# A change to a kernel

A Trainium2 kernel in raw Bass for eight cores. Each change is traced through the code before it is run; then its result is given, and at the end why.

## The inputs

From the reference program:

~~~python
D_MODEL = 1024
BATCH = 1
SEQ = 16384
DEPTH = 1
DEC_BATCH = 8
DEC_SEQ = 32
PAST_LEN = 4096
CHUNK = 64
MIX_WIDTH = D_MODEL
CONV_WIDTH = MIX_WIDTH // 2
CONV_HEADS = 8
CONV_K = 3
CONV_HIST = CONV_K - 1
POOL_WIDTH = MIX_WIDTH - CONV_WIDTH
POOL_WINDOWS = (2, 4, 8, 16)
POOL_GROUPS = len(POOL_WINDOWS)
POOL_GROUP = POOL_WIDTH // POOL_GROUPS
POOL_HIST = max(POOL_WINDOWS) - 1
IN_COLS = 3 * CONV_WIDTH + POOL_WIDTH
D_FF = 4 * D_MODEL
PLE_DIM = 256
EPS = 1e-6
kernel_name = "hybrid_conv_pool_streaming_encoder_step"
def setup_inputs(seed: int = 0) -> dict:
    key = jax.random.key(seed)
    ks = jax.random.split(key, 24)
    f32 = jnp.float32
    nrm = lambda k, s, sc: jax.random.normal(k, s, f32) * sc
    gain = lambda k, s: 1.0 + 0.05 * jax.random.normal(k, s, f32)
    return {
        "x_prompt": nrm(ks[0], (BATCH, SEQ, D_MODEL), 1.0),
        "x_sample": nrm(ks[1], (DEC_BATCH, DEC_SEQ, D_MODEL), 1.0),
        "state_conv": nrm(ks[2], (DEPTH, DEC_BATCH, CONV_HIST, CONV_WIDTH), 1.0),
        "state_pool": nrm(ks[3], (DEPTH, DEC_BATCH, POOL_HIST, POOL_WIDTH), 1.0),
        "p_prompt": nrm(ks[4], (DEPTH, BATCH, SEQ, PLE_DIM), 1.0),
        "p_sample": nrm(ks[5], (DEPTH, DEC_BATCH, DEC_SEQ, PLE_DIM), 1.0),
        "g_mix": gain(ks[6], (DEPTH, D_MODEL)),
        "w_in": nrm(ks[7], (DEPTH, D_MODEL, IN_COLS), D_MODEL ** -0.5),
        "w_conv": nrm(ks[8], (DEPTH, CONV_K, CONV_WIDTH), CONV_K ** -0.5),
        "w_pool": nrm(ks[9], (DEPTH, POOL_GROUPS, POOL_GROUP, POOL_GROUP), POOL_GROUP ** -0.5),
        "pool_scale": gain(ks[10], (DEPTH, POOL_WIDTH)),
        "w_out": nrm(ks[11], (DEPTH, MIX_WIDTH, D_MODEL), MIX_WIDTH ** -0.5),
        "g_mlp": gain(ks[12], (DEPTH, D_MODEL)),
        "w_up": nrm(ks[13], (DEPTH, D_MODEL, D_FF), D_MODEL ** -0.5),
        "w_down": nrm(ks[14], (DEPTH, D_FF, D_MODEL), D_FF ** -0.5),
        "g_ple": gain(ks[15], (DEPTH, D_MODEL)),
        "w_ple": nrm(ks[16], (DEPTH, PLE_DIM, D_MODEL), PLE_DIM ** -0.5),
        "w_ple_gate": nrm(ks[17], (DEPTH, D_MODEL, D_MODEL), D_MODEL ** -0.5),
        "g_final": gain(ks[18], (D_MODEL,)),
    }
~~~

## The kernel

This version passes the check below. Parts that the changes do not touch are left out, as marked.

~~~python
import contextlib
import numpy as np
import concourse.bass as bass
import concourse.mybir as mybir
from concourse.bass_utils import run_bass_kernel_spmd
F32 = mybir.dt.float32
BF16 = mybir.dt.bfloat16
AF = mybir.ActivationFunctionType
ALU = mybir.AluOpType
NCORES = 8
D = 1024
KD = 8
NPT = 2048
NSAMP = 32
NTOK = NPT + NSAMP
NHALO = 16
NT = 5
TS = (416, 416, 416, 416, 416)
OFF = tuple(sum(TS[:t]) for t in range(NT + 1))
assert OFF[NT] == NTOK
TW0 = TS[0] + NHALO
TM = max(TS)
L = NT - 1
LASTP = TS[L] - NSAMP
DFF = 4096
NB = 8
FB = DFF // NB
NI4 = D // 256
EPS = 1e-6
WINDOWS = (2, 4, 8, 16)
ARENA_BYTES = 212736
ZORDER = [("u", 0), ("u", 1), ("u", 2), ("u", 3), ("v", 0), ("v", 1), ("c", 0), ("c", 1), ("b", 0), ("b", 1),
          ("v", 2), ("v", 3), ("c", 2), ("c", 3), ("b", 2), ("b", 3)]
ZBASE = {"b": 0, "c": 512, "v": 1024, "u": 1536}
CHUNK_COLS = tuple(ZBASE[kind] + 128 * c for kind, c in ZORDER[::2])
NCST = 16 + 64 + 68 + 32
TREE_ON_POOL = (
# ... lines 38 to 43 left out
TREE_S_ON_POOL = {(0, 0), (2, 0), (2, 1), (2, 2), (3, 0), (3, 1), (3, 2), (3, 3)}
MS = (352, 352, 344, 344, 344, 344)
NM = len(MS)
MO = tuple(sum(MS[:m]) for m in range(NM + 1))
MM = max(MS)
PAIRS = NM // 2
assert MO[NM] == NTOK
NORMS = ((0, 0), (1, 0), (2, 0), (3, 0), (4, 0), (0, 1), (1, 1), (2, 1), (3, 1), (4, 1), (5, 1),
         (0, 2), (1, 2), (0, 3), (1, 3), (2, 2), (3, 2), (2, 3), (4, 2), (5, 2), (3, 3), (4, 3))
NI = {tg: m for m, tg in enumerate(NORMS)}
SECOND = {(5, 2), (4, 3)}
BEFORE = {m: max(i for i in range(m) if (NORMS[i] in SECOND) == (tg in SECOND)) if tg not in ((0, 0), (5, 2)) else 0 for tg, m in NI.items()}
GATES_IN = ((), (0, 1), (2,))
GATES_AT = 14
LM = NM - 1
UPS = [(p, c, h) for p in range(PAIRS) for ss in ([(0, 1), *((q,) for q in range(2, 8))] if p == 0 else [(q,) for q in range(8)])
       for h in range(2) for q in ss for c in range(4 * q, 4 * q + 4)]
UI = {u: i for i, u in enumerate(UPS)}
UPP = len(UPS) // PAIRS
M1, M2, M6, M5, M7, M3, M4 = range(7)
DORD = [(i, j) for i in range(D // 256) for j in range(7)]
DORD.remove((1, M1))
DORD.insert(2, (1, M1))
DI = {ij: n for n, ij in enumerate(DORD)}
XDONE = 28 * PAIRS
class Seen:
    def __init__(self, h):
        self.h, self.top = h, {}
    def wait_ge(self, sem, n):
        if self.top.get(sem, 0) < n:
            self.top[sem] = n
            self.h.wait_ge(sem, n)
class Bump:
    def __init__(self, base, limit):
        self.p = base
        self.limit = limit
    def take(self, nbytes):
        nbytes = (nbytes + 31) // 32 * 32
        o = self.p
        self.p += nbytes
        assert self.p <= self.limit, ("SBUF arena overflow", self.p, self.limit)
        return o
class Ctx:
    pass
def build_program():
    nc = bass.Bass("TRN2", target_bir_lowering=False)
    stack = contextlib.ExitStack()
    def din(name, shape):
        return nc.dram_tensor(name, list(shape), F32, kind="ExternalInput").ap()
    def dout(name, shape):
        return nc.dram_tensor(name, list(shape), F32, kind="ExternalOutput").ap()
    def sem(name):
        return stack.enter_context(nc.semaphore(name))
# ... lines 97 to 105 left out
    arena = stack.enter_context(nc.sbuf_tensor("arena", [128, ARENA_BYTES // 4], F32))
    PS = [stack.enter_context(nc.psum_tensor("ps%d" % i, [128, 512], F32)) for i in range(8)]
    ACCB = 6
    def vf32(off, n):
        return arena[:, off // 4: off // 4 + n]
    def vbf(off, n):
        return arena[:, off // 4: off // 4 + n // 2].bitcast(BF16)
    per = Bump(0, ARENA_BYTES)
    W = [TW0] + list(TS[1:])
    X = vf32(per.take(KD * (NHALO + NTOK) * 4), KD * (NHALO + NTOK)).rearrange("p (k n) -> p k n", k=KD)
# ... lines 116 to 120 left out
    ones = vf32(per.take(512), 128)
    epsb = vf32(per.take(64), 16)
    RT = [vf32(per.take(TW0 * 4), TW0) for _ in range(4)]
    RM = [vf32(per.take(MM * 4), MM) for _ in range(4)]
# ... lines 125 to 127 left out
    RING = [vbf(win_o + 8192 * q, 4096) for q in range(4)]
    BT = 2 * 16 * MM
    T_o = per.take(6656 + 2 * KD * TW0)
    HA_o = (T_o + 6656, T_o)
    HZ = [vbf(HA_o[i], KD * W[i]).rearrange("p (k n) -> p k n", k=KD) for i in range(2)]
    SQ_o = per.take(KD * TM * 4)
    TMP = [vf32(per.take(MM * 4), MM) for _ in range(6)]
    assert per.p >= T_o + 3 * BT
    U_o = per.p
    def hm(m):
        return vbf(T_o + m % 2 * 2 * KD * MM, KD * MS[m]).rearrange("p (k n) -> p k n", k=KD)
    r = Bump(U_o, ARENA_BYTES)
    mix1_o = r.take(2 * KD * TM)
    CP, CS = Ctx(), Ctx()
    def piece(k, size, dt=4):
        o = r.take(k * size * dt)
        return (vf32(o, k * size) if dt == 4 else vbf(o, k * size)).rearrange("p (k n) -> p k n", k=k)
    CP.n, CS.n = TM, NSAMP
    CP.dT = piece(4, TM, 2)
    wpl = vbf(r.take(1024), 512).rearrange("p (g n) -> p g n", g=4)
    r.p = max(r.p, U_o + BT)
    CP.S, CP.vS, CP.acc, CP.U, CP.hcv = piece(2, TM + 15), piece(2, TM + 2), piece(2, TM), piece(4, TM + 15), piece(4, TM + 2)
    n = NSAMP
    CS.S, CS.vS, CS.U, CS.hcv, CS.acc, CS.dT = piece(2, n + 15), piece(2, n + 2), piece(4, n + 15), piece(4, n + 2), piece(2, n), piece(4, n, 2)
    for i, c in enumerate((CP, CS)):
        c.so = vf32(so_o[i], 68).rearrange("p (c n) -> p c n", c=4)
    mix0_o = r.take(2 * KD * TM)
    MIX = [vbf(o, KD * TM).rearrange("p (k n) -> p k n", k=KD) for o in (mix0_o, mix1_o)]
    wout = vbf(r.take(16384), 8192).rearrange("p (h k n) -> p h k n", h=2, k=KD)
# ... lines 157 to 159 left out
    NS = [vbf(N_o + 4096 * i, 2048).rearrange("p (k n) -> p k n", k=16) for i in range(2)]
    wple = vbf(q.take(4096), 2048).rearrange("p (k n) -> p k n", k=2)
    PT = [vbf(q.take(4 * MM), 2 * MM).rearrange("p (k n) -> p k n", k=2) for _ in range(2)]
    R3 = [vf32(q.take(MM * 4), MM) for _ in range(2)]
    FH = [F_o[key] + 16 * MM for key in ((0, 0), (1, 0), (0, 1), (1, 1))]
    WG = [[vbf(o, 2048).rearrange("p (c k n) -> p c k n", c=2, k=KD) for o in os_] for os_ in (FH, [win_o + 4096 * i for i in range(4)])]
    TMG = [vf32(o + 4096, MM) for o in FH]
    def units(off, p):
        return vbf(off, 16 * MS[2 * p]).rearrange("p (k n) -> p k n", k=16)
    def FB_(p, par, half):
        return units(F_o[par, half], p)
    def TB(p, j):
        return FB_(p, 0, 1) if j == 3 else units(T_o + BT * {2: 0, 1: 1, 4: 2}[j], p)
    g = Bump(U_o, U_o + 4 * BT)
    HG = [vbf(o, KD * MM).rearrange("p (k n) -> p k n", k=KD) for o in (N_o, SQ_o, N_o, T_o, T_o + 2 * KD * MM, N_o)]
    SQA = vf32(SQ_o, KD * TM)
    SQ = SQA[:, 0:7 * TW0].rearrange("p (k n) -> p k n", k=7)
    SQB = vf32(g.take(KD * TM * 4), KD * TM)
    PT.append(vbf(g.take(4 * MM), 2 * MM).rearrange("p (k n) -> p k n", k=2))
    TMG_LAST = [vf32(g.take(MM * 4), MM) for _ in range(6)]
    def xt_(t, full=False):
        return X[:, :, 0 if full and t == 0 else NHALO + OFF[t]:NHALO + OFF[t] + TS[t]]
    def xs(t, k, full=False):
        return xt_(t, full)[:, k, :]
    def xm(m, k):
        return X[:, k, NHALO + MO[m]:NHALO + MO[m] + MS[m]]
    def xm4(m, half):
        return X[:, 4 * half:4 * half + 4, NHALO + MO[m]:NHALO + MO[m] + MS[m]]
    def width(t, g):
        return MS[t] if g else W[t]
    def tmg(m, d):
        b = TMG if m <= GATES_IN[2][-1] else TMG_LAST
        return b[(8 * m + d) % len(b)][:, 0:MS[m]], len(b)
    def scale_at(t, g):
        if g == 0:
            return RT[2 * (t % 2)]
        if g == 1:
            return RM[t % 4]
        if g == 2:
            return RT[t % 4]
        return R3[t % 2]
    def hg(m):
        return HG[m][:, :, 0:MS[m]]
    def sq_at(t, g):
        return SQB if (t, g) in SECOND else SQA
    cst_in, wpl_in, ple_in = sem("cst_in"), sem("wpl_in"), sem("ple_in")
    gate_in = [sem("gate_in%d" % i) for i in range(4)]
# ... lines 207 to 214 left out
    z_mm = {kind: sem("z_mm_" + kind) for kind in "uvcb"}
    pm_mm, o_mm, n_mm, u_mm, d_mm, g_mm = (sem(s + "_mm") for s in ("pm", "o", "n", "u", "d", "g"))
    sq0, sq0v, sq0a = sem("sq0"), sem("sq0v"), sem("sq0a")
    sq, nadd, nsum = sem("sq"), [sem("nadd0"), sem("nadd1")], sem("nsum")
    ln, scale, scale2 = sem("ln"), sem("scale"), sem("scale2")
    xg = [sem("xg%d" % t) for t in range(NT)]
    z_ev = {kind: sem("z_ev_" + kind) for kind in "uvcb"}
    tree, diff, fix, tap0, taps, acc, keep_u, keep_c, pm_ev = (
        sem(s) for s in ("tree", "diff", "fix", "tap0", "taps", "acc", "keep_u", "keep_c", "pm_ev"))
    z_ev_s = {kind: sem("zs_ev_" + kind) for kind in "uvcb"}
    tree_s, diff_s, tap0_s, taps_s, acc_s = (sem(s + "_s") for s in ("tree", "diff", "tap0", "taps", "acc"))
    so_done, so_done_s = sem("so_done"), sem("so_done_s")
    o_ev = sem("o_ev")
    h_done, relu, f_done, d_ev = sem("h_done"), sem("relu"), sem("f_done"), sem("d_ev")
    t_sum = [None] + [sem("t_sum%d" % j) for j in range(1, 5)]
    s_sum = [None] + [sem("s_sum%d" % j) for j in range(1, 5)]
    gh_done, g_sig, g_mul, x_ev = sem("gh_done"), sem("g_sig"), sem("g_mul"), sem("x_ev")
    y_sc, y_done = sem("y_sc"), sem("y_done")
    fsq, fsqp, fsqd, exp_table, fin_ps, fin_sb = (sem(s) for s in ("fsq", "fsqp", "fsqd", "exp_table", "fin_ps", "fin_sb"))
    yv, yp, ya = sem("yv"), sem("yp"), sem("ya")
    ya_4, sb_4, yp_4 = sem("ya_4"), sem("sb_4"), sem("yp_4")
    BANK = {}
    def nth(p, i, j):
        return 28 * p + DI[i, j] + 1
    def tree_at(c, k):
        return c * (c + 1) // 2 + k
    def taken(kind, t, c):
        return [(z_ev[kind], 4 * t + c + 1)] + ([(z_ev_s[kind], c + 1)] if t == L else [])
    def tensor(h):
        pe = Seen(h)
        busy, kept, rot = [[] for _ in range(8)], {ACCB, ACCB + 1}, [0]
        def bank(name, evicted):
            while rot[0] % 8 in kept:
                rot[0] += 1
            b = rot[0] % 8
            rot[0] += 1
            for s, n in busy[b]:
                pe.wait_ge(s, n)
            busy[b] = evicted
            BANK[name] = b
            return PS[b]
        def z(t, i):
            kind, c = ZORDER[i]
            ps = bank(("z", t, kind, c), taken(kind, t, c))
            pe.wait_ge(win_in[i // 2], 16)
            for k in range(KD):
                pe.wait_ge(xg[t], k + 1 if (t, i) == (0, 0) else KD)
                m = h.matmul(ps[:, 0:W[t]], lhsT=win[:, i // 2, k, i % 2 * 128:i % 2 * 128 + 128], rhs=HZ[t % 2][:, k, 0:W[t]],
                             start=(k == 0), stop=(k == 7))
            m.then_inc(z_mm[kind], 1)
        def pm(t, c):
            ps = bank(("pm", t, c), [(pm_ev, 4 * t + c + 1)])
            pe.wait_ge(wpl_in, 16)
            pe.wait_ge(diff, 4 * t + c + 1)
            if t == 0:
                pe.wait_ge(fix, 2 * c + 2)
            n = LASTP if t == L else TS[t]
            m = h.matmul(ps[:, 0:n], lhsT=wpl[:, c, :], rhs=CP.dT[:, c, 0:n], start=True, stop=True)
            if t == L:
                pe.wait_ge(diff_s, c + 1)
                m = h.matmul(ps[:, LASTP:TS[t]], lhsT=wpl[:, c, :], rhs=CS.dT[:, c, :], start=True, stop=True)
            m.then_inc(pm_mm, 1)
        def o(t, d):
            ps = bank(("o", t, d), [(o_ev, 8 * t + d + 1)])
            pe.wait_ge(wout_in[d // 4], 16)
            pe.wait_ge(pm_ev, 4 * t + 4)
            pe.wait_ge(z_ev["b"], 4 * t + 4)
            if t == L:
                pe.wait_ge(z_ev_s["b"], 4)
            for i, k in enumerate((4, 5, 6, 7, 0, 1, 2, 3)):
                m = h.matmul(ps[:, 0:TS[t]], lhsT=wout[:, d // 4, k, (d % 4) * 128:(d % 4) * 128 + 128], rhs=MIX[t % 2][:, k, 0:TS[t]],
                             start=(i == 0), stop=(i == 7))
            m.then_inc(o_mm, 1)
        def total(t, g):
            m, n = NI[t, g], width(t, g)
            ps = bank(("n", t, g), [(y_done, 8 * t + 8)] if g == 3 else [(gh_done, KD * (t + 1))] if g == 2 and t >= 4 else [(ln, m + 1)])
            pe.wait_ge(ones_set, 1)
            pe.wait_ge(nsum, m)
            h.matmul(ps[:, 0:n], lhsT=ones, rhs=scale_at(t, g)[:, 0:n], start=True, stop=True).then_inc(n_mm, 1)
        def up(u):
            p, c, half = UPS[u]
            m, n = 2 * p + half, 16 * p + c // 4
            ps = bank(("u", u), [(relu, u + 1)])
            pe.wait_ge(ring_in[n % 4], 16 * (n // 4 + 1))
            w = RING[n % 4].rearrange("p (k n) -> p k n", k=KD)
            for k in range(KD):
                pe.wait_ge(h_done, KD * m + k + 1)
                mm = h.matmul(ps[:, 0:MS[m]], lhsT=w[:, k, c % 4 * 128:c % 4 * 128 + 128], rhs=hm(m)[:, k, :], start=(k == 0), stop=(k == 7))
            mm.then_inc(u_mm, 1)
        def product(p, i, j):
# ... lines 305 to 313 left out
            if j == M1:
                pe.wait_ge(ring_in[ev % 4], 16 * (ev // 4 + 1))
                w, f = wa[:, :, 0:128], FB_(p, 0, 0)
            elif j == M2:
                pe.wait_ge(ring_in[(ev + 1) % 4], 16 * (ev // 4 + 1))
                w, f = wb[:, :, 0:128], FB_(p, 1, 0)
            elif j == M6:
                pe.wait_ge(s_sum[2], 4 * p + i + 1)
                w, f = NS[1], TB(p, 2)
            elif j == M5:
                pe.wait_ge(s_sum[1], 4 * p + i + 1)
                w, f = wa[:, :, 128:256], TB(p, 1)
            elif j == M7:
                pe.wait_ge(s_sum[3], 4 * p + i + 1)
                w, f = NS[0], TB(p, 3)
            elif j == M3:
                pe.wait_ge(s_sum[4], 4 * p + i + 1)
                pe.wait_ge(f_done, UPP * (p + 1))
# ... lines 332 to 334 left out
            for k in range(16):
                if j in (M1, M2):
                    pe.wait_ge(f_done, UI[p, 2 * k + (j == M2), 0] + 1)
                elif j != M3:
                    pe.wait_ge(t_sum[{M6: 2, M5: 1, M7: 3, M4: 4}[j]], 4 * p + k // 4 + 1)
                mm = h.matmul(ps[:, 0:n], lhsT=w[:, k, :], rhs=f[:, k, :], start=(first and k == 0), stop=(k == 15), skip_group_check=not first)
            mm.then_inc(d_mm, 1)
        def embed(m, d):
            ps = bank(("e", m, d), [(x_ev if m == LM and d >= 6 else g_mul, 8 * m + d + 1)])
            pe.wait_ge(ple_in, 16)
            pe.wait_ge(p_in[m], 16)
            for k in range(2):
                h.matmul(ps[:, 0:MS[m]], lhsT=wple[:, k, d * 128:(d + 1) * 128], rhs=PT[2 if m == LM else m % 2][:, k, 0:MS[m]], start=(k == 0), stop=(k == 1))
        def gate(m, d):
            embed(m, d)
            ps = bank(("g", m, d), [(g_sig, 8 * m + d + 1)])
            at = [p for p in range(PAIRS) if m in GATES_IN[p]]
            pe.wait_ge(gate_in[d // 2], 16 * (at[0] if at else PAIRS))
            w = WG[0 if at else 1][d // 2]
            for k in range(KD):
                pe.wait_ge(gh_done, KD * m + k + 1)
                mm = h.matmul(ps[:, 0:MS[m]], lhsT=w[:, d % 2, k, :], rhs=hg(m)[:, k, :], start=(k == 0), stop=(k == 7))
            mm.then_inc(g_mm, 1)
        def quarter(ps, q):
            a = (0, 2, 4, 6)[q]
            pe.wait_ge(ones_set, 1)
            pe.wait_ge(sq0a, q + 1)
            m = h.matmul(ps[:, 0:TW0], lhsT=ones, rhs=SQ[:, a, :], start=(q == 0), stop=(q == 3))
            if q == 3:
                m.then_inc(n_mm, 1)
        def warm(k, times):
            pe.wait_ge(xg[0], k + 1)
            for _ in range(times):
                h.matmul(PS[ACCB + 1][:, 0:TS[0]], lhsT=HZ[0][:, k, 0:128], rhs=HZ[0][:, k, 0:TS[0]], start=True, stop=True)
        ps = bank(("n", 0, 0), [(ln, 1)])
# ... lines 370 to 434 left out
                product(p, i, j)
        for m in (3, 4, 5):
            for d in range(KD):
                gate(m, d)
                if (m, d) in ((3, 3), (4, 3)):
                    total(m + 1, 2)
                    kept.add(BANK["n", m + 1, 2])
                if m >= 4 and d == 1:
                    kept.discard(BANK["n", m, 2])
                if m == 5 and d == 7:
                    kept.discard(BANK["n", 3, 3])
                if m >= 4 and d == 6:
                    total(m - 1, 3)
                    kept.add(BANK["n", m - 1, 3])
        ps = bank(("n", LM, 3), [])
        for k in range(KD):
            if k in (0, 1, 2, 6):
                pe.wait_ge(fsq, (1, 2, 3, 0, 0, 0, 4)[k])
            elif k == 7:
                pe.wait_ge(fsqd, 1)
            else:
                pe.wait_ge(fsqp, k - 2)
            m = h.matmul(ps[:, 0:MS[LM]], lhsT=ones, rhs=SQA[:, k * TM:k * TM + MS[LM]], start=(k == 0), stop=(k == 7))
        m.then_inc(n_mm, 1)
    def adder(e, h, t, g, half, part):
        m, n, sqs = NI[t, g], width(t, g), sq_at(t, g)
        base = 4 * half * TM
        if part < 2:
            w = (2 * n, n)[part]
            e.wait_ge(sq, 2 * m - 1 + half)
            e.wait_ge(nadd[half], 2 * (m - 1) + part)
            h.tensor_tensor(out=sqs[:, base:base + w], in0=sqs[:, base:base + w], in1=sqs[:, base + w:base + 2 * w], op=ALU.add).then_inc(nadd[half], 1)
            return
        e.wait_ge(nadd[0], 2 * m)
        e.wait_ge(nadd[1], 2 * m)
        if g == 0 and t >= 2:
            e.wait_ge(acc, 4 * (t - 1))
        if g == 1 and t >= 4:
            e.wait_ge(h_done, KD * (t - 3))
        if g == 2:
            e.wait_ge(z_ev["b"], 4 * NT)
            e.wait_ge(z_ev_s["b"], 4)
            e.wait_ge(gh_done, KD * (t - 3) if t >= 4 else 0)
        if g == 3 and t < 2:
            e.wait_ge(o_mm, 8 * NT)
        if g == 3 and t >= 2:
            e.wait_ge(scale, NI[t - 2, 3] + 1)
        h.tensor_tensor(out=scale_at(t, g)[:, 0:n], in0=sqs[:, 0:n], in1=sqs[:, 4 * TM:4 * TM + n], op=ALU.add).then_inc(nsum, 1)
    def tree_add(e, h, t, c, k, sample=False):
        C, done, dif, uev = (CS, tree_s, diff_s, z_ev_s["u"]) if sample else (CP, tree, diff, z_ev["u"])
# ... lines 485 to 499 left out
    def vector(h):
        v = Seen(h)
        def ev(t, kind, c, sample=False):
            C, N = (CS, NSAMP) if sample else (CP, LASTP if t == L else TS[t])
# ... lines 504 to 511 left out
            if kind == "u":
# ... lines 513 to 515 left out
                i = h.tensor_tensor(out=C.U[:, c, 15 - lead:15 + N], in0=src, in1=rt[:, z0 - lead:z0 + N], op=ALU.mult)
            elif kind == "v":
                v.wait_ge(scale2, t + 1)
                v.wait_ge(done["c"], (0 if sample else 4 * t) + c - 1)
                i = h.tensor_tensor(out=C.vS[:, slot, 2 - lead:2 + N], in0=src, in1=r2[:, z0 - lead:z0 + N], op=ALU.mult)
            elif kind == "c":
                v.wait_ge(done["v"], (0 if sample else 4 * t) + c + 1)
                if t and not sample:
# ... lines 524 to 530 left out
        def dif(t, c, sample=False):
            C, n = (CS, NSAMP) if sample else (CP, LASTP if t == L else TS[t])
            v.wait_ge(tree_s if sample else tree, (0 if sample else 10 * t) + tree_at(c, c) + 1)
            if t and not sample:
                v.wait_ge(pm_mm, 4 * (t - 1) + c + 1)
            h.scalar_tensor_tensor(out=C.dT[:, c, 0:n], in0=C.S[:, c % 2, 15:15 + n], scalar=1.0 / WINDOWS[c], in1=C.U[:, c, 15:15 + n],
                                   op0=ALU.mult, op1=ALU.subtract).then_inc(diff_s if sample else diff, 1)
# ... lines 538 to 552 left out
        def add(t, c, k, sample=False):
            if (c, k) not in (TREE_S_ON_POOL if sample else TREE_ON_POOL[t]):
                tree_add(v, h, t, c, k, sample)
        def o_add(t, d):
            v.wait_ge(o_mm, 8 * t + d + 1)
            h.tensor_tensor(out=xs(t, d), in0=xs(t, d), in1=PS[BANK["o", t, d]][:, 0:TS[t]], op=ALU.add).then_inc(o_ev, 1)
        def state_out(C, n, which, done):
            v.wait_ge(z_ev_s["c"] if C is CS else z_ev["c"], 4 if C is CS else 4 * NT)
            h.tensor_copy(out=C.so[:, :, 0:2], in_=C.hcv[:, :, n:n + 2]).then_inc(done, 1)
        def state_out2(C, n, done):
            v.wait_ge(z_ev_s["u"] if C is CS else z_ev["u"], 4 if C is CS else 4 * NT)
            v.wait_ge(done, 1)
            h.tensor_copy(out=C.so[:, :, 2:17], in_=C.U[:, :, n:n + 15]).then_inc(done, 1)
        def xh(m, k):
            p = m // 2
            v.wait_ge(scale, NI[m, 1] + 1)
            v.wait_ge(o_ev, 8 * (m if p == 0 else 3 if p == 1 else 4) + (8 if p else k + 1))
            if p == 0:
                v.wait_ge(z_mm["b"], 4 * (L + m))
            else:
                v.wait_ge(d_mm, nth(p - 1, NI4 - 1, M6))
            h.scalar_tensor_tensor(out=hm(m)[:, k, :], in0=xm(m, k), scalar=gcol[:, 1, k:k + 1], in1=RM[m % 4][:, 0:MS[m]],
                                   op0=ALU.mult, op1=ALU.mult).then_inc(h_done, 1)
        def up_relu(u):
            n = MS[2 * UPS[u][0]]
            v.wait_ge(u_mm, u + 1)
            v.wait_ge(f_done, u - 5)
            h.tensor_scalar_max(out=TMP[u % 6][:, 0:n], in0=PS[BANK["u", u]][:, 0:n], scalar1=0.0).then_inc(relu, 1)
        def hidden_sum(p, j, q):
# ... lines 582 to 589 left out
            else:
                v.wait_ge(t_sum[2], 4 * p + q + 1)
                v.wait_ge(nsum, NI[((5, 1), (1, 3), (2, 3))[p]])
                a, b = FB_(p, 1, 1) if j == 1 else FB_(p, 1, 0), TB(p, 2)
            h.tensor_tensor(out=TB(p, j)[:, ks, :], in0=a[:, ks, :], in1=b[:, ks, :], op=ALU.add if j == 2 else ALU.subtract).then_inc(t_sum[j], 1)
# ... lines 595 to 621 left out
        def d_add(p, i, j):
            n = MS[2 * p]
            v.wait_ge(d_mm, nth(p, i, j))
            v.wait_ge(o_ev, 8 * NT)
            if j in (M2, M7, M3):
                v.wait_ge(d_ev, nth(p, i, {M2: M1, M7: M5, M3: M6}[j]))
            x = xm(2 * p + (j in (M6, M5, M7, M3)), 2 * i + (j in (M5, M7, M4)))
            ps = PS[BANK[{M2: "a", M5: "c", M3: "c"}.get(j, "b"), p, i]][:, 0:n]
            h.tensor_tensor(out=x, in0=x, in1=ps, op=ALU.add).then_inc(d_ev, 1)
        def gh(m, k):
            v.wait_ge(scale, NI[m, 2] + 1)
            v.wait_ge(d_ev, 28 * (m // 2 + 1))
            v.wait_ge(d_mm, nth(m // 2, NI4 - 1, M7) if m < 3 else nth(PAIRS - 1, NI4 - 1, M6 if m < 5 else M7))
            h.scalar_tensor_tensor(out=hg(m)[:, k, :], in0=xm(m, k), scalar=gcol[:, 2, k:k + 1], in1=(PS[BANK["n", m, 2]] if m >= 4 else scale_at(m, 2))[:, 0:MS[m]],
                                   op0=ALU.mult, op1=ALU.mult).then_inc(gh_done, 1)
        def g_prod(m, d):
            v.wait_ge(g_sig, 8 * m + d + 1)
            ps, sig = PS[BANK["e", m, d]][:, 0:MS[m]], tmg(m, d)[0]
            h.tensor_tensor(out=ps if m == LM and d >= 6 else sig, in0=ps, in1=sig, op=ALU.mult).then_inc(g_mul, 1)
        def y(m, k):
            v.wait_ge(scale, NI[m, 3] + 1)
            h.scalar_tensor_tensor(out=xm(m, k), in0=xm(m, k), scalar=gcol[:, 3, k:k + 1], in1=PS[BANK["n", m, 3]][:, 0:MS[m]],
                                   op0=ALU.mult, op1=ALU.mult).then_inc(y_done, 1)
        h.memset(epsb, EPS).then_inc(eps_set, 1)
        h.memset(ones, 1.0 / D).then_inc(ones_set, 1)
        v.wait_ge(cst_in, 16)
        h.tensor_copy(out=CS.U[:, :, 0:15], in_=sthist[:, :, 2:17]).then_inc(hist_set, 1)
# ... lines 649 to 877 left out
        for p in range(PAIRS):
            for u in range(8 if p == 0 else 0, UPP):
                up_relu(UPP * p + u)
                if GATES_IN[p]:
                    m, two = 2 * p - 2, len(GATES_IN[p]) == 2
                    if 9 <= u < 13 or (two and 17 <= u < 21):
                        for k in range(2):
                            gh(m + (u >= 17), 2 * (u - (17 if u >= 17 else 9)) + k)
                    if u in (2, 6):
                        adder(v, h, m + (u == 6), 2, 0, 0)
                        adder(v, h, m + (u == 6), 2, 0, 1)
                    if u in (3, 7):
                        adder(v, h, m + (u == 7), 2, 1, 0)
                        adder(v, h, m + (u == 7), 2, 1, 1)
                        adder(v, h, m + (u == 7), 2, 0, 2)
                    g = u - GATES_AT - 1
                    if 0 <= g < 8 * len(GATES_IN[p]):
                        g_prod(m + g // 8, g % 8)
                    if u == 34 or (two and u == 39):
                        adder(v, h, m + (u == 39), 3, 0, 0)
                        adder(v, h, m + (u == 39), 3, 0, 1)
                    if u == 35 or (two and u == 40):
                        adder(v, h, m + (u == 40), 3, 1, 0)
                        adder(v, h, m + (u == 40), 3, 1, 1)
                        adder(v, h, m + (u == 40), 3, 0, 2)
                    if 40 < u < 45 or (two and 45 <= u < 49):
                        for k in range(2):
# ... lines 905 to 917 left out
            for i, j in DORD:
# ... lines 919 to 941 left out
                if i == NI4 - 1 and j in (M6, M5, M7, M3, M4):
                    for q in {M6: range(3), M5: range(3, 7), M7: range(7, 10), M3: range(10, 13), M4: range(13, 16)}[j]:
                        if last_pair:
                            if q < 8:
                                gh(3, q)
                        else:
                            xh(2 * p + 2 + q // 8, q % 8)
        for half, part in ((0, 0), (0, 1), (1, 0), (1, 1), (0, 2)):
            adder(v, h, 4, 2, half, part)
        for d in range(KD):
            g_prod(3, d)
            if d >= 3 and d < 7:
                gh(4, 2 * d - 6)
                gh(4, 2 * d - 5)
            if d == 6:
                adder(v, h, 5, 2, 0, 0)
                adder(v, h, 5, 2, 0, 1)
        adder(v, h, 5, 2, 1, 0)
        adder(v, h, 5, 2, 1, 1)
        adder(v, h, 5, 2, 0, 2)
        for d in range(KD):
            g_prod(4, d)
            if d >= 5:
                for k in {5: (0, 1), 6: (2, 3, 4), 7: (5, 6, 7)}[d]:
                    gh(5, k)
        for d in range(KD):
            y(3, d)
            g_prod(5, d)
        n = MS[LM]
        for d in (6, 7):
            v.wait_ge(g_mul, 8 * LM + d + 1)
            v.wait_ge(x_ev, 8 * LM + d)
            h.tensor_tensor(out=xm(LM, d), in0=xm(LM, d), in1=PS[BANK["e", LM, d]][:, 0:n], op=ALU.add).then_inc(x_ev, 1)
        v.wait_ge(x_ev, 8 * NM)
        v.wait_ge(nsum, NI[3, 3])
        v.wait_ge(n_mm, NI[3, 3] + 1)
        h.tensor_tensor(out=SQA[:, 7 * TM:7 * TM + n], in0=xm(LM, 7), in1=xm(LM, 7), op=ALU.mult).then_inc(fsqd, 1)
        for k in range(5):
            y(LM - 1, k)
        for k in (0, 2, 4, 6, 7):
            v.wait_ge(fin_ps, 1)
            v.wait_ge(fsq, 4)
            v.wait_ge(fsqp, 3)
            h.scalar_tensor_tensor(out=xm(LM, k), in0=xm(LM, k), scalar=gcol[:, 3, k:k + 1], in1=PS[BANK["n", LM, 3]][:, 0:n],
                                   op0=ALU.mult, op1=ALU.mult).then_inc(yv, 1)
# ... lines 987 to 1003 left out
    def scalar(h):
        a = Seen(h)
        def times_g(t, k):
            if t:
                a.wait_ge(x_in[t][k // 4], 16)
            else:
                a.wait_ge(x0_in[k // 2], 16)
            if t >= 2:
                a.wait_ge(z_mm["b"], 4 * (t - 1))
            a.wait_ge(cst_in, 16)
            h.activation(out=HZ[t % 2][:, k, 0:W[t]], in_=xs(t, k, True), func=AF.Copy, scale=gcol[:, 0, k:k + 1]).then_inc(xg[t], 1)
        def squares(t, g, half):
            m, n = NI[t, g], width(t, g)
            if g == 0:
                a.wait_ge(x_in[t][half], 16)
            elif g == 1:
                a.wait_ge(o_ev, 8 * (0, 1, 2, 3, 4, 4)[t] + 4 * half + 4)
            elif g == 2:
                a.wait_ge(d_ev, 28 * (t // 2 + 1))
                a.wait_ge(d_mm, 28 * (t // 2 + 1))
            else:
                a.wait_ge(x_ev, 8 * t + 4 * half + 4)
                a.wait_ge(g_mm, 8 * (GATES_IN[t // 2 + 1][-1] + 1) if t < 3 else 0)
            a.wait_ge(nsum, BEFORE[m])
            if m == 1:
                a.wait_ge(n_mm, 1)
            out = sq_at(t, g)[:, 4 * half * TM:4 * half * TM + 4 * n].rearrange("p (k n) -> p k n", k=4)
            h.activation(out=out, in_=xm4(t, half) if g else xt_(t, True)[:, 4 * half:4 * half + 4, :], func=AF.Square).then_inc(sq, 1)
        def root(t, g):
            m, n = NI[t, g], width(t, g)
            dst, ps = scale_at(t, g)[:, 0:n], PS[BANK["n", t, g]][:, 0:n]
            a.wait_ge(eps_set, 1)
            a.wait_ge(n_mm, m + 1)
            h.activation(out=dst, in_=ps, func=AF.Ln, bias=epsb[:, 0:1]).then_inc(ln, 1)
            a.wait_ge(ln, m + 1)
            h.activation(out=ps if g == 3 or (g == 2 and t >= 4) else dst, in_=dst, func=AF.Exp, scale=-0.5).then_inc(scale, 1)
            if g == 0:
                a.wait_ge(scale, m + 1)
                if t >= 2:
                    a.wait_ge(z_ev["v"], 4 * (t - 1))
                h.activation(out=RT[2 * (t % 2) + 1][:, 0:n], in_=dst, func=AF.Square).then_inc(scale2, 1)
        def roll_u(t, c):
            a.wait_ge(diff, 4 * t + c + 1)
            if t == 0:
                a.wait_ge(fix, 2 * c + 2)
            h.copy(out=CP.U[:, c, 0:15], in_=CP.U[:, c, TS[t]:TS[t] + 15]).then_inc(keep_u, 1)
        def roll_c(t, c):
            a.wait_ge(taps, 2 * (4 * t + c) + 2)
            h.copy(out=CP.hcv[:, c, 0:2], in_=CP.hcv[:, c, TS[t]:TS[t] + 2]).then_inc(keep_c, 1)
# ... lines 1053 to 1066 left out
        def pool_mix(t, c):
            a.wait_ge(pm_mm, 4 * t + c + 1)
            a.wait_ge(o_mm, 8 * (t - 1))
            h.activation(out=MIX[t % 2][:, 4 + c, 0:TS[t]], in_=PS[BANK["pm", t, c]][:, 0:TS[t]], func=AF.Copy,
                         scale=ccol[:, 12 + c:13 + c]).then_inc(pm_ev, 1)
        def hidden(u):
# ... lines 1073 to 1080 left out
            if GATES_IN[p] and c >= 16:
                a.wait_ge(g_mm, 8 * (GATES_IN[p][-1] + 1))
                a.wait_ge(x_ev, 8 * (GATES_IN[p][-1] + 1))
            h.activation(out=FB_(p, c % 2, half)[:, c // 2, :], in_=TMP[u % 6][:, 0:n], func=AF.Square).then_inc(f_done, 1)
        def sigmoid(m, d):
            out, n = tmg(m, d)
            a.wait_ge(g_mm, 8 * m + d + 1)
            a.wait_ge(x_ev, 8 * m + d + 1 - n)
            h.activation(out=out, in_=PS[BANK["g", m, d]][:, 0:MS[m]], func=AF.Sigmoid).then_inc(g_sig, 1)
        a.wait_ge(eps_set, 1)
# ... lines 1091 to 1216 left out
                        sigmoid(m + g // 8, g % 8)
                    if v in (39, 44)[:len(GATES_IN[p])]:
                        root(m + (v == 44), 3)
                    if v in (31, 36)[:len(GATES_IN[p])]:
                        for half in range(2):
                            squares(m + (v == 36), 3, half)
        for half in range(2):
            squares(4, 2, half)
        for m in (3, 4):
            for d in range(KD):
                sigmoid(m, d)
                if m == 3 and d in (4, 5):
                    squares(5, 2, d - 4)
                if (m, d) in ((3, 3), (4, 4)):
                    root(m + 1, 2)
                if m == 4 and d == 1:
                    squares(3, 3, 1)
                if (m, d) == (3, 7) or (m, d) == (4, 6):
                    squares(m, 3, 0)
                if m == 4 and d == 7:
                    root(3, 3)
        n = MS[LM]
        def final_square(k):
            a.wait_ge(x_ev, 8 * LM + k + 1)
            a.wait_ge(nsum, NI[3, 3])
            h.activation(out=SQA[:, k * TM:k * TM + n], in_=xm(LM, k), func=AF.Square).then_inc(fsq, 1)
        def final_g(k):
            a.wait_ge(x_ev, 8 * LM + k + 1)
            if k == 1:
                a.wait_ge(fsq, 2)
            else:
                a.wait_ge(fsqp, k - 2)
            h.activation(out=xm(LM, k), in_=xm(LM, k), func=AF.Copy, scale=gcol[:, 3, k:k + 1]).then_inc(ya, 1)
        def gain_4(k):
            a.wait_ge(sq, 2 * NI[4, 3])
            h.activation(out=xm(4, k), in_=xm(4, k), func=AF.Copy, scale=gcol[:, 3, k:k + 1]).then_inc(ya_4, 1)
        for d in range(KD):
            sigmoid(LM, d)
            if d == 1:
                squares(LM - 1, 3, 1)
            if d in (2, 3, 6):
                gain_4({2: 5, 3: 6, 6: 7}[d])
            if d == 4:
                final_square(0)
            if d == 5:
                final_square(1)
                final_g(1)
            if d == 6:
                final_square(2)
        root(LM - 1, 3)
        a.wait_ge(scale, NI[4, 3] + 1)
        h.activation(out=R3[0][:, 0:MS[4]], in_=R3[0][:, 0:MS[4]], func=AF.Exp, scale=-0.5).then_inc(sb_4, 1)
        final_square(6)
        final_g(3)
        final_g(5)
        rt, ps = R3[LM % 2], PS[BANK["n", LM, 3]][:, 0:n]
        a.wait_ge(n_mm, len(NORMS) + 1)
        a.wait_ge(scale, NI[3, 3] + 1)
        h.activation(out=rt[:, 0:n], in_=ps, func=AF.Ln, bias=epsb[:, 0:1]).then_inc(ln, 1)
        a.wait_ge(ln, len(NORMS) + 1)
        h.activation(out=ps, in_=rt[:, 0:n], func=AF.Exp, scale=-0.5).then_inc(fin_ps, 1)
        a.wait_ge(fin_ps, 1)
        h.activation(out=rt[:, 0:n], in_=rt[:, 0:n], func=AF.Exp, scale=-0.5).then_inc(fin_sb, 1)
        for k in (6, 7):
            a.wait_ge(yp_4, k - 4)
            h.dma_start(out=yt[4][:, k * MS[4]:(k + 1) * MS[4]], in_=xm(4, k)).then_inc(stored, 16)
        for k in (1, 3, 5):
            a.wait_ge(yp, (k + 1) // 2)
            h.dma_start(out=yt[LM][:, k * n:(k + 1) * n], in_=xm(LM, k)).then_inc(stored, 16)
    def gpsimd(h):
        p = Seen(h)
        loaded = [0]
        def load_win(i):
            h.dma_start(out=win[:, i, :, :], in_=w_in[i].rearrange("p (k n) -> p k n", k=KD)).then_inc(win_in[i], 16)
# ... lines 1291 to 1309 left out
        def load_p(m):
            if m < 2:
                p.wait_ge(o_mm, 8 * NT)
            elif m < LM:
                p.wait_ge(g_mm, 8 * (m - 1))
            else:
                p.wait_ge(d_mm, XDONE)
            h.dma_start(out=PT[2 if m == LM else m % 2][:, :, 0:MS[m]], in_=ppt[m].rearrange("p (k n) -> p k n", k=2)).then_inc(p_in[m], 16)
        def load_gate(p_, i):
            p.wait_ge(d_mm, nth(p_ - 1, NI4 - 1, (M1, M2, M7, M3)[i]))
            h.dma_start(out=WG[0][i], in_=w_gate[i].rearrange("p (c k n) -> p c k n", c=2, k=KD)).then_inc(gate_in[i], 16)
        def add(t, c, k, sample=False):
            if (c, k) in (TREE_S_ON_POOL if sample else TREE_ON_POOL[t]):
                tree_add(p, h, t, c, k, sample)
        def repair(c, j):
            tmp = CP.S[:, 1 - c % 2, 15:31]
            if j == 0:
                p.wait_ge(cst_in, 16)
                p.wait_ge(tree, tree_at(c, c) + 1)
                h.tensor_tensor(out=tmp, in0=CP.S[:, c % 2, 15:31], in1=invc[:, c, :], op=ALU.mult).then_inc(fix, 1)
            else:
                p.wait_ge(fix, 2 * c + 1)
                p.wait_ge(diff, c + 1)
                h.tensor_tensor(out=CP.dT[:, c, 0:16], in0=tmp, in1=CP.U[:, c, 15:31], op=ALU.subtract).then_inc(fix, 1)
        def g_add(m, d):
            p.wait_ge(g_mul, 8 * m + d + 1)
            h.tensor_tensor(out=xm(m, d), in0=xm(m, d), in1=tmg(m, d)[0], op=ALU.add).then_inc(x_ev, 1)
        def norm_adds(t, g, *parts):
            for half, part in parts:
                adder(p, h, t, g, half, part)
        for i in range(8):
            if i == 0:
# ... lines 1342 to 1356 left out
        add(0, 2, 0)
        norm_adds(1, 0, (0, 0))
        repair(2, 0)
        norm_adds(1, 0, (0, 1))
        repair(2, 1)
        add(0, 3, 1)
        norm_adds(1, 0, (1, 0))
        repair(3, 0)
        norm_adds(1, 0, (1, 1))
        repair(3, 1)
        norm_adds(1, 0, (0, 2))
        for c in range(4):
            for k in range(c + 1):
                add(1, c, k)
        norm_adds(2, 0, (0, 0), (0, 1), (1, 0), (1, 1), (0, 2))
        norm_adds(3, 0, (0, 0), (1, 0), (0, 1), (1, 1), (0, 2))
        add(2, 1, 1)
        add(2, 2, 0)
        add(2, 2, 2)
        norm_adds(4, 0, (0, 0), (1, 0))
        add(2, 3, 2)
        norm_adds(4, 0, (0, 1))
        add(2, 3, 3)
        norm_adds(4, 0, (1, 1), (0, 2))
        add(3, 0, 0)
        add(3, 1, 1)
        add(3, 2, 0)
        add(3, 2, 2)
        norm_adds(0, 1, (0, 1), (1, 0), (1, 1))
        add(3, 3, 1)
        norm_adds(0, 1, (0, 2))
        add(3, 3, 3)
        norm_adds(1, 1, (0, 0), (1, 0), (1, 1), (0, 2))
        norm_adds(2, 1, (0, 0), (0, 1), (1, 0), (1, 1), (0, 2))
        add(4, 0, 0, True)
        add(4, 1, 0)
# ... lines 1393 to 1404 left out
        ALLP = ((0, 0), (1, 0), (0, 1), (1, 1), (0, 2))
        norm_adds(3, 1, *ALLP)
        p.wait_ge(o_mm, 8 * NT)
        h.dma_start(out=wple, in_=w_ple.rearrange("p (k n) -> p k n", k=2)).then_inc(ple_in, 16)
        load_p(0)
        load_p(1)
        load()
        norm_adds(4, 1, *ALLP)
        load(2)
        norm_adds(5, 1, *ALLP)
        load(7)
        for p_ in range(1, PAIRS):
# ... lines 1417 to 1435 left out
        for i in range(4):
            h.dma_start(out=WG[1][i], in_=w_gate[i].rearrange("p (c k n) -> p c k n", c=2, k=KD)).then_inc(gate_in[i], 16)
        load_p(4)
        load_p(5)
        for m in (3, 4, 5):
            if m == 3:
                for d in range(7):
                    g_add(3, d)
                norm_adds(3, 3, (0, 0))
                g_add(3, 7)
                norm_adds(3, 3, (0, 1))
            else:
                g_add(m, 0)
                norm_adds(m - 1, 3, (1, 0))
                g_add(m, 1)
                norm_adds(m - 1, 3, (1, 1), (0, 2))
                g_add(m, 2)
                g_add(m, 3)
            if m == 4:
                g_add(m, 4)
                norm_adds(m, 3, (0, 0))
                g_add(m, 5)
                norm_adds(m, 3, (0, 1))
                g_add(m, 6)
                g_add(m, 7)
        n = MS[LM]
        def square(k, done):
            h.tensor_tensor(out=SQA[:, k * TM:k * TM + n], in0=xm(LM, k), in1=xm(LM, k), op=ALU.mult).then_inc(done, 1)
        p.wait_ge(nsum, NI[3, 3])
        p.wait_ge(x_ev, 8 * LM + 4)
        square(3, fsqp)
        g_add(LM, 4)
        g_add(LM, 5)
        p.wait_ge(x_ev, 8 * LM + 5)
        square(4, fsqp)
        p.wait_ge(x_ev, 8 * LM + 6)
        square(5, fsqp)
        for i, k in enumerate((5, 6, 7)):
            p.wait_ge(ya_4, i + 1)
            p.wait_ge(sb_4, 1)
            h.tensor_tensor(out=xm(4, k), in0=xm(4, k), in1=R3[0][:, 0:MS[4]], op=ALU.mult).then_inc(yp_4, 1)
        for i, k in enumerate((1, 3, 5)):
            p.wait_ge(ya, i + 1)
            p.wait_ge(fin_sb, 1)
            h.tensor_tensor(out=xm(LM, k), in0=xm(LM, k), in1=R3[LM % 2][:, 0:n], op=ALU.mult).then_inc(yp, 1)
    def sync(h):
        s = Seen(h)
        h.dma_start(out=cst, in_=cstd).then_inc(cst_in, 16)
        for q in range(4):
            h.dma_start(out=X[:, 2 * q:2 * q + 2, 0:TW0], in_=xt[0][:, 2 * q * TW0:(2 * q + 2) * TW0].rearrange("p (k n) -> p k n", k=2)).then_inc(x0_in[q], 16)
        for t in range(2, NT):
            if t == 2:
# ... lines 1488 to 1498 left out
        def store(m, k):
            s.wait_ge(y_done, 8 * m + k + 2)
            h.dma_start(out=yt[m][:, k * MS[m]:(k + 2) * MS[m]].rearrange("p (k n) -> p k n", k=2),
                        in_=X[:, k:k + 2, NHALO + MO[m]:NHALO + MO[m] + MS[m]]).then_inc(stored, 16)
# ... lines 1503 to 1522 left out
def _cst(core, w_conv, pool_scale, sconv, spool, gains):
    out = np.empty((128, NCST), np.float32)
    out[:, 0:12] = w_conv.reshape(12, 128).T
    out[:, 12:16] = pool_scale.reshape(4, 128).T
    for g, w in enumerate(WINDOWS):
        cnt = np.minimum(np.arange(16) + 1, w) if core == 0 else np.full(16, w)
        out[:, 16 + 16 * g:32 + 16 * g] = (1.0 / cnt.astype(np.float32))[None, :]
    hist = np.concatenate([sconv, spool], axis=0).reshape(17, 4, 128)
    out[:, 80:148] = hist.transpose(2, 1, 0).reshape(128, 68)
    out[:, 148:180] = np.stack(gains).reshape(32, 128).T
    return out
def _rows(w, k):
    return np.ascontiguousarray(w.reshape(k, 128, -1).transpose(1, 0, 2).reshape(128, -1))
# ... lines 1536 to 1570 left out
    def state(a):
        return np.ascontiguousarray(a.reshape(128, 4, 17).transpose(2, 1, 0).reshape(17, 512))
# ... lines 1573 to 1577 left out
~~~

## The check

Each version is built for the chip and then run in the instruction-level simulator with its race detector on. The run must end, and the outputs must be finite and agree with the reference within bounds. A version can fail by a data race, a semaphore race, a deadlock, NaN or inf, wrong values, a read of memory that it has not written, or a refusal by the build. The simulator fills memory that was never written with NaN and refuses most reads of bytes that still belong to an earlier tile.

## Change 1, to the kernel above

~~~diff
--- before.py
+++ after.py
@@ -230,7 +230,7 @@
     s_sum = [None] + [sem("s_sum%d" % j) for j in range(1, 5)]
     gh_done, g_sig, g_mul, x_ev = sem("gh_done"), sem("g_sig"), sem("g_mul"), sem("x_ev")
     y_sc, y_done = sem("y_sc"), sem("y_done")
-    fsq, fsqp, fsqd, exp_table, fin_ps, fin_sb = (sem(s) for s in ("fsq", "fsqp", "fsqd", "exp_table", "fin_ps", "fin_sb"))
+    fsq, fsqp, fsqd, sq01, fin_ps, fin_sb = (sem(s) for s in ("fsq", "fsqp", "fsqd", "sq01", "fin_ps", "fin_sb"))
     yv, yp, ya = sem("yv"), sem("yp"), sem("ya")
     ya_4, sb_4, yp_4 = sem("ya_4"), sem("sb_4"), sem("yp_4")
     BANK = {}
@@ -447,14 +447,16 @@
                     total(m - 1, 3)
                     kept.add(BANK["n", m - 1, 3])
         ps = bank(("n", LM, 3), [])
-        for k in range(KD):
-            if k in (0, 1, 2, 6):
-                pe.wait_ge(fsq, (1, 2, 3, 0, 0, 0, 4)[k])
-            elif k == 7:
+        for k in range(1, KD):
+            if k == 1:
+                pe.wait_ge(sq01, 1)
+            elif k < 4:
+                pe.wait_ge(fsq, k + 1)
+            elif k < 7:
+                pe.wait_ge(fsqp, k - 3)
+            else:
                 pe.wait_ge(fsqd, 1)
-            else:
-                pe.wait_ge(fsqp, k - 2)
-            m = h.matmul(ps[:, 0:MS[LM]], lhsT=ones, rhs=SQA[:, k * TM:k * TM + MS[LM]], start=(k == 0), stop=(k == 7))
+            m = h.matmul(ps[:, 0:MS[LM]], lhsT=ones, rhs=SQA[:, k * TM:k * TM + MS[LM]], start=(k == 1), stop=(k == 7))
         m.then_inc(n_mm, 1)
     def adder(e, h, t, g, half, part):
         m, n, sqs = NI[t, g], width(t, g), sq_at(t, g)
@@ -956,18 +958,19 @@
             if d == 6:
                 adder(v, h, 5, 2, 0, 0)
                 adder(v, h, 5, 2, 0, 1)
-        adder(v, h, 5, 2, 1, 0)
-        adder(v, h, 5, 2, 1, 1)
-        adder(v, h, 5, 2, 0, 2)
         for d in range(KD):
+            if d < 3:
+                adder(v, h, 5, 2, *((1, 0), (1, 1), (0, 2))[d])
             g_prod(4, d)
-            if d >= 5:
-                for k in {5: (0, 1), 6: (2, 3, 4), 7: (5, 6, 7)}[d]:
-                    gh(5, k)
+            for k in {4: (0, 1, 2, 3), 5: (4, 5), 6: (6, 7)}.get(d, ()):
+                gh(5, k)
+        n = MS[LM]
         for d in range(KD):
             y(3, d)
             g_prod(5, d)
-        n = MS[LM]
+            if d == 6:
+                v.wait_ge(fsq, 2)
+                h.tensor_tensor(out=SQA[:, TM:TM + n], in0=SQA[:, TM:TM + n], in1=SQA[:, 0:n], op=ALU.add).then_inc(sq01, 1)
         for d in (6, 7):
             v.wait_ge(g_mul, 8 * LM + d + 1)
             v.wait_ge(x_ev, 8 * LM + d)
@@ -1229,7 +1232,7 @@
                     squares(5, 2, d - 4)
                 if (m, d) in ((3, 3), (4, 4)):
                     root(m + 1, 2)
-                if m == 4 and d == 1:
+                if m == 4 and d == 3:
                     squares(3, 3, 1)
                 if (m, d) == (3, 7) or (m, d) == (4, 6):
                     squares(m, 3, 0)
@@ -1242,10 +1245,8 @@
             h.activation(out=SQA[:, k * TM:k * TM + n], in_=xm(LM, k), func=AF.Square).then_inc(fsq, 1)
         def final_g(k):
             a.wait_ge(x_ev, 8 * LM + k + 1)
-            if k == 1:
-                a.wait_ge(fsq, 2)
-            else:
-                a.wait_ge(fsqp, k - 2)
+            a.wait_ge(fsq, k + 1 if k < 4 else 0)
+            a.wait_ge(fsqp, k - 3 if k >= 4 else 0)
             h.activation(out=xm(LM, k), in_=xm(LM, k), func=AF.Copy, scale=gcol[:, 3, k:k + 1]).then_inc(ya, 1)
         def gain_4(k):
             a.wait_ge(sq, 2 * NI[4, 3])
@@ -1254,8 +1255,8 @@
             sigmoid(LM, d)
             if d == 1:
                 squares(LM - 1, 3, 1)
-            if d in (2, 3, 6):
-                gain_4({2: 5, 3: 6, 6: 7}[d])
+            if d in (2, 3, 4):
+                gain_4(d + 3)
             if d == 4:
                 final_square(0)
             if d == 5:
@@ -1263,10 +1264,10 @@
                 final_g(1)
             if d == 6:
                 final_square(2)
+                final_square(3)
         root(LM - 1, 3)
         a.wait_ge(scale, NI[4, 3] + 1)
         h.activation(out=R3[0][:, 0:MS[4]], in_=R3[0][:, 0:MS[4]], func=AF.Exp, scale=-0.5).then_inc(sb_4, 1)
-        final_square(6)
         final_g(3)
         final_g(5)
         rt, ps = R3[LM % 2], PS[BANK["n", LM, 3]][:, 0:n]
@@ -1461,15 +1462,12 @@
         n = MS[LM]
         def square(k, done):
             h.tensor_tensor(out=SQA[:, k * TM:k * TM + n], in0=xm(LM, k), in1=xm(LM, k), op=ALU.mult).then_inc(done, 1)
-        p.wait_ge(nsum, NI[3, 3])
-        p.wait_ge(x_ev, 8 * LM + 4)
-        square(3, fsqp)
         g_add(LM, 4)
         g_add(LM, 5)
-        p.wait_ge(x_ev, 8 * LM + 5)
-        square(4, fsqp)
-        p.wait_ge(x_ev, 8 * LM + 6)
-        square(5, fsqp)
+        p.wait_ge(nsum, NI[3, 3])
+        for k in (4, 5, 6):
+            p.wait_ge(x_ev, 8 * LM + k + 1)
+            square(k, fsqp)
         for i, k in enumerate((5, 6, 7)):
             p.wait_ge(ya_4, i + 1)
             p.wait_ge(sb_4, 1)
~~~

### Trace

1. Hunks in order.
 - Semaphore `exp_table` becomes `sq01`.
 - The last norm's matmuls on TensorE run k=1..7 instead of 0..7, with waits `sq01`, `fsq`, `fsqp`, `fsqd`.
 - VectorE: the three closing `adder(5, 2)` parts are spread over d=0,1,2 of the m=4 loop. `gh(5)` starts at d=4. A new add of SQA slot 0 into slot 1 follows `g_prod(5,6)`.
 - ScalarE: `squares(3, 3, 1)` moves from d=1 to d=3 of m=4.
 - `final_g` gets new waits, `gain_4(7)` moves to d=4, `final_square(3)` replaces `final_square(6)`.
 - Pool: squares 4,5,6 replace 3,4,5, and they follow `g_add(LM, 5)`.

2. Renamed semaphore. No printed line uses `exp_table` apart from its creation, so the rename closes on the printed text. Some parts of the streams are left out.

3. Does the last sum count every square exactly once? ScalarE writes slots 0,1,2,3 with `fsq` 1..4. VectorE adds slot 0 into slot 1 after `v.wait_ge(fsq, 2)` and raises `sq01` to 1. TensorE reads k=1 after `sq01`, k=2 after `fsq` 3, k=3 after `fsq` 4, k=4,5,6 after `fsqp` 1,2,3 and k=7 after `fsqd`. `start=(k == 1)` opens the group. All eight appear once. The add is fp32 in SBUF with both inputs on partition 0, legal for VectorE.

4. Are the xm(LM, k) tiles overwritten before they are squared? `final_g(1)` waits `fsq` 2, `final_g(3)` waits 4, and `final_g(5)` waits `fsqp` 2, where square 5 is the second Pool square. VectorE's last loop waits `fsq` 4 and `fsqp` 3, which covers 0,2,4,6; k=7 is squared by VectorE under `fsqd`, and TensorE consumes it before `fin_ps`. These close.

5. Pool square 6: it waits x_ev 8*5+7 = 47, which VectorE's d=6 add raises after `v.wait_ge(x_ev, 46)`. x_ev 46 is `g_add(LM, 5)`, now issued before the squares. No cycle. The slots 4..6 of SQA were last read by norm (3,3); `p.wait_ge(nsum, NI[3, 3])` stands before the loop.

6. Can VectorE stall at `v.wait_ge(fsq, 2)`? `final_square(1)` needs x_ev 42, raised by `g_add(5,1)`, which needs g_mul 42 from the earlier `g_prod(5,1)`. Pool's norm (4,3) part (1,0) before it needs sq 42 from `squares(4,3,1)` at LM, d=1. `sigmoid(5,5)` needs x_ev 46-6 = 40. All lie earlier, so it ends. `final_square(3)` needs x_ev 44, from `g_add(5,3)`, again earlier.

7. `gain_4`: order is still 5,6,7 at d=2,3,4, and each waits sq 2*21 = 42, raised at d=1. Pool's three multiplications take ya_4 1,2,3. This closes.

8. `gh(5)` at d=4 waits scale 19+1 = 20 from `root(5,2)`, which ScalarE issues after `sigmoid(4,4)`. That sigmoid needs x_ev 37-6 = 31. The `squares(3,3,1)` before it needs x_ev 32, from `g_add(3,7)`. Pool between `g_add(4,0)` and `g_add(4,1)` waits for sq 40 from that same `squares`, which is after `sigmoid(4,3)` with x_ev 30. No circle.

9. Now the split adder. Norm indices: (5,2) is 19, (3,3) is 20, (4,3) is 21. `nsum` counts one per norm, and the increments of 19 (VectorE) and 20 (Pool) come from different engines. What ordered them before? The whole adder of (5,2), `(0, 2)` included, stood ahead of `g_prod(4, 0)`. Pool does `g_add(4,0)` under g_mul 33 and only then its (3,3) parts. So nsum 19 preceded nsum 20 by that chain.

10. After the change VectorE runs: part (1,0), `g_prod(4,0)` (g_mul 33), part (1,1), `g_prod(4,1)` (34), part (0,2) (the nsum increment), `g_prod(4,2)` (35). Pool runs: `g_add(4,0)` on 33, (3,3) part (1,0), `g_add(4,1)` on 34, then (1,1) and (0,2), its nsum increment, and only afterwards `g_add(4,2)` on 35. So g_mul 34 does not cover VectorE's part (0,2).

11. Does another wait of Pool's close it? Part (1,0) needs nadd[1] >= 2*19 = 38, met by VectorE's (1,1). Part (0,2) needs both nadd >= 40, Pool's own increments, plus scale >= NI[1,3]+1 = 15, long past. None names VectorE's (0,2).

12. Does the delayed `squares(3, 3, 1)` close it through sq 40? It waits `nsum` BEFORE[20] = 18 and x_ev 32. On its queue it follows `sigmoid(4,3)`, which needs g_mm 36, so TensorE's `gate(4,3)`. Would that gate's bank need g_mul 35? Allocation order is e40 g40 e41 g41 e42 g42 e43 g43, two banks per gate. Even with three banks kept, five rotate, and g43 lands on e41, which asks g_mul 34. More free banks ask for less. Reaching e42, hence 35, would take a rotation of three. `total(5,2)`, the first line that waits nsum 19, comes after `gate(4,3)`. So this path gives no order either. The move delays Pool in practice but does not order it.

13. Consequence: `total(5, 2)` does `pe.wait_ge(nsum, m)` with m=19, and then reads RT[1], `scale_at(5,2)`. From nsum 18, either VectorE's increment for norm 19 or Pool's for norm 20 may be the one that reaches 19. If Pool's came first, TensorE would read RT[1] before VectorE wrote it. `squares(4, 3, 0)` on ScalarE waits BEFORE[21] = 19 too, and writes SQB, which VectorE's part (0,2) reads. Its x_ev 36 wait does reach past g_mul 35, so only the TensorE reader is exposed. The Trainium skill states that the engines are independent and synchronise only through semaphores, so the short VectorE path is no order.

14. Weighing. The final-square rework, the gain moves and the queue progress close on explicit waits. The nsum increments for (5,2) and (3,3) lost their order when part (0,2) moved behind `g_prod(4,1)`. On a typical schedule VectorE is one instruction away while Pool has three, so values would likely be right, but the wait for 19 can be met by two unordered increments. The detector should report this as a semaphore race, ahead of any wrong number; the unordered RT[1] read is the same fault seen as data.

Verdict before the run: it fails with a semaphore race (chance of passing: 18 in 100).

### Result

The version failed with a semaphore race.

~~~text
SemaphoreRace: Pool (I-5895) increments semaphore 159:nsum from 19 to 20 and is not ordered after PE (I-5161)'s wait for it >= 19, which can be met by DVE (I-8856) (incremented it to 19) and also by this update: on hardware the wait may pass after either.
~~~

## Trying a fix

Steps 9 to 13 found it: PE's wait for nsum >= 19 is `total(5, 2)`; DVE's 19 is norm (5,2), Pool's 20 norm (3,3). Pool must wait for nsum 19 before its increment, which keeps the split adder and also covers `squares(4, 3, 0)`.

~~~diff
--- before.py
+++ after.py
@@ -482,4 +482,6 @@
         if g == 3 and t >= 2:
             e.wait_ge(scale, NI[t - 2, 3] + 1)
+        if (t, g) == (3, 3):
+            e.wait_ge(nsum, m - 1)
         h.tensor_tensor(out=scale_at(t, g)[:, 0:n], in0=sqs[:, 0:n], in1=sqs[:, 4 * TM:4 * TM + n], op=ALU.add).then_inc(nsum, 1)
     def tree_add(e, h, t, c, k, sample=False):
~~~

With m = 20 Pool waits for nsum 19, which only VectorE's sum for (5,2) can supply, so 20 always follows 19. VectorE's sum needs g_mul 34, nadd 38 and gh_done 16, none from Pool's (3,3) sum, so no cycle appears. The nadd waits are already chained across the two norms. A second fault in the reworked final squares or an unprinted line remains the risk, a small one. Chance of passing: 88 in 100.

The patched version passed the check.

The run confirms that Pool's wait for `nsum` 19 gives the two increments their order; the patched version was not run on a chip. It cures the fault and keeps the split adder and the rest of the change. It gives up only Pool's freedom to finish norm (3,3) ahead of VectorE's part `(0, 2)`. `squares(4, 3, 0)` needed no mending: its x_ev 36 wait already follows both increments. VectorE's sum does not wait for g_mul 34 either: it follows `g_prod(4, 1)`, which raises that count, in VectorE's own queue.

## Why change 1 failed

A wait for a count is safe from a later increment if that increment is ordered after the wait, or after the increments that the wait counted. In the starting kernel all of `adder(v, h, 5, 2, ...)` stood before `g_prod(4, 0)`, so the g_mul 33 that Pool's `g_add(4, 0)` waits for gave that order.

A chip would be exposed too: if Pool came first, TensorE could read `scale_at(5, 2)` before VectorE wrote it. How often that would happen was not measured.

The trace in hindsight. The forecast was right, and by the true cause. Steps 9 to 12 decided it: g_mul 34 does not cover VectorE's part `(0, 2)`, and no other Pool wait does.

One detail of step 9 is false: Pool does not do all its (3,3) parts after `g_add(4,0)`, since parts `(0, 0)` and `(0, 1)` are issued in the m=3 pass before it. The conclusion stands, because the `nsum` increment is in part `(0, 2)`, which does come after. Step 13's further doubt about RT[1] is the same missing order, and the repair covers it. Step 12's bank count rested on a guess about how many banks are kept ("Even with three banks kept"). The result agrees with it, since the checker found no order there. The patched version keeps the reworked final squares and the moved `gain_4`, so within the check the doubts closed in steps 3 to 8 are settled.

To carry over. When an increment of a semaphore shared by two engines moves later past other signals, recount which signal the other engine's next increment waits on, and check that this increment is ordered after the wait for the earlier count, or after the increments which that wait counts.
